# A change to a kernel

A Trainium2 kernel in raw Bass. Each change is traced through the code before it is run; then its result is given, and at the end why.

## The inputs

From the reference program:

~~~python
D_MODEL = 1024
BATCH = 1
SEQ = 512
DEPTH = 2
DEC_BATCH = 8
DEC_SEQ = 1
PAST_LEN = 2048
PAGE_SIZE = 128
N_A = DEPTH // 2
N_B = DEPTH - N_A
PLE_DIM = 256
EPS = 1e-6
GLA_HEADS = 4
GLA_DK = D_MODEL // 2
GLA_DV = D_MODEL
GLA_HK = GLA_DK // GLA_HEADS
GLA_HV = GLA_DV // GLA_HEADS
GATE_RANK = 16
GATE_NORM = 16.0
CHUNK = 64
GLA_IN = 2 * GLA_DK + 2 * GLA_DV + GATE_RANK
SB_HEADS = 16
SB_HD = D_MODEL // SB_HEADS
SB_WIDTH = SB_HEADS * SB_HD
Q_BLOCK = 128
SB_BIAS_INIT = -8.0
kernel_name = 'yoco_gla_stickbreaking_step'
_drawn_inputs = setup_inputs
def setup_inputs(seed: int = 0) -> dict:
    key = jax.random.key(seed)
    ks = jax.random.split(key, 24)
    n_pages = PAST_LEN // PAGE_SIZE
    n_pool = (DEC_BATCH * n_pages * 5) // 4
    def nrm(k, shape, scale=1.0):
        return jax.random.normal(k, shape, jnp.float32) * scale
    perm = jax.random.permutation(ks[5], n_pool)[:DEC_BATCH * n_pages]
    page_table = perm.reshape(DEC_BATCH, n_pages).astype(jnp.int32)
    return {
        'x_prompt': nrm(ks[0], (BATCH, SEQ, D_MODEL)),
        'x_sample': nrm(ks[1], (DEC_BATCH, DEC_SEQ, D_MODEL)),
        'state_gla': nrm(ks[2], (N_A, DEC_BATCH, GLA_HEADS, GLA_HK, GLA_HV), 0.3),
        'cache_k': nrm(ks[3], (n_pool, PAGE_SIZE, SB_HEADS, SB_HD)),
        'cache_v': nrm(ks[4], (n_pool, PAGE_SIZE, SB_HEADS, SB_HD)),
        'page_table': page_table,
        'p_prompt': nrm(ks[6], (DEPTH, BATCH, SEQ, PLE_DIM)),
        'p_sample': nrm(ks[7], (DEPTH, DEC_BATCH, DEC_SEQ, PLE_DIM)),
        'g_pre': 1.0 + nrm(ks[8], (DEPTH, D_MODEL), 0.05),
        'w_ple_gate': nrm(ks[9], (DEPTH, D_MODEL, D_MODEL), D_MODEL ** -0.5),
        'w_ple_up': nrm(ks[10], (DEPTH, PLE_DIM, D_MODEL), 0.5 * PLE_DIM ** -0.5),
        'g_ple': 1.0 + nrm(ks[11], (DEPTH, D_MODEL), 0.05),
        'gla_w_in': nrm(ks[12], (N_A, D_MODEL, GLA_IN), D_MODEL ** -0.5),
        'gla_w_gk2': nrm(ks[13], (N_A, GATE_RANK, GLA_DK), GATE_RANK ** -0.5),
        'gla_b_gk': nrm(ks[14], (N_A, GLA_DK), 0.1),
        'gla_g_out': 1.0 + nrm(ks[15], (N_A, GLA_HV), 0.05),
        'gla_w_out': nrm(ks[16], (N_A, GLA_DV, D_MODEL), 0.5 * GLA_DV ** -0.5),
        'g_kv': 1.0 + nrm(ks[17], (D_MODEL,), 0.05),
        'w_kv': nrm(ks[18], (D_MODEL, 2 * SB_WIDTH), D_MODEL ** -0.5),
        'sb_w_in': nrm(ks[19], (N_B, D_MODEL, 2 * SB_WIDTH), D_MODEL ** -0.5),
        'sb_bias': SB_BIAS_INIT + nrm(ks[22], (N_B, SB_HEADS), 0.3),
        'sb_w_out': nrm(ks[20], (N_B, SB_WIDTH, D_MODEL), 0.5 * SB_WIDTH ** -0.5),
        'g_final': 1.0 + nrm(ks[21], (D_MODEL,), 0.05),
    }
def setup_inputs(seed=0):
    import zlib
    import numpy as np
    out = dict(_drawn_inputs(seed))
    spreads = {}
    factors = {'cache_k': 8.0,
     'cache_v': 7.744,
     'g_ple': 8.0,
     'gla_g_out': 4.168,
     'sb_w_in': 8.0,
     'sb_bias': 8.0,
     'sb_w_out': 7.562}
    for name, (base, spread) in spreads.items():
        noise = np.random.default_rng([zlib.crc32(name.encode()), seed]).standard_normal(out[name].shape)
        drawn = base * np.exp(spread * noise) if base else spread * noise
        out[name] = __import__('jax').numpy.asarray(drawn.astype(out[name].dtype))
    for name, factor in factors.items():
        out[name] = (out[name] * factor).astype(out[name].dtype)
    return out
~~~

## The kernel

This version passes the check below. Parts that the changes do not touch are left out, as marked.

~~~python
import concourse.bass as bass
from concourse import mybir
from contextlib import ExitStack
F32 = mybir.dt.float32
F32R = mybir.dt.float32r
BF16 = mybir.dt.bfloat16
I32 = mybir.dt.int32
ALU = mybir.AluOpType
ACT = mybir.ActivationFunctionType
AX = mybir.AxisListType
P = 128
D = 1024
KT = D // P
NP_TOK = 512
NS = 8
# ... lines 16 to 25 left out
SH, HD = 16, 64
NPG = 16
PAST = P * NPG
NPAGES = NS * NPG
# ... lines 30 to 48 left out
S_BLOCKS = [(name, k) for name, n in S_STAGES for k in range(n)]
S_FIRST = {name: sum(n for _, n in S_STAGES[:i]) for i, (name, _) in enumerate(S_STAGES)}
S_DONE = {name: S_FIRST[name] + n for name, n in S_STAGES}
S_BANK = {"qk": 2, "v": 6, "g": 2, "wo": 5, "up": 6, "ple": 7, "q1": 5}
S_WIDE = S_FIRST["q1"]
NSB = len(S_BLOCKS)
# ... lines 55 to 59 left out
PAGES_THROUGH = {}
_n = 0
for _j in range(PHASES["g1"][0]):
    _n = min(NPAGES, _n + PAGES_AT.get(_j, 0))
    PAGES_THROUGH[_j] = _n
assert _n == NPAGES
FEW = PAGES_THROUGH[PHASES["up0"][0] - 1]
SLOT_OF = [i % 8 if i < S_WIDE else (i - S_WIDE) % 4 for i in range(NSB)]
SLOT_OF += [n % 4 if n < FEW else (4, 5, 6, 0, 1, 2, 3)[(n - FEW) % 7] for n in range(2 * NPAGES)]
SLOT_TURN, SLOT_LAST = [], []
for _e, _s in enumerate(SLOT_OF):
    _before = [i for i in range(_e) if SLOT_OF[i] == _s]
    SLOT_TURN.append(len(_before) + 1)
    SLOT_LAST.append(_before[-1] if _before else None)
QUAD = 4
PAIR_BUF, PAIR_TURN = {}, {}
for _p in range(1, NJOBS // 2):
    _first = PHASES[UNSPLIT[0]][0] // 2
    _native = _first <= _p < PHASES["K"][0] // 2
    PAIR_BUF[_p] = (_p - _first) % 4 if _native else _p % 2
    PAIR_TURN[_p] = sum(b == PAIR_BUF[_p] for b in PAIR_BUF.values())
ZW = NPG * P + SH
ZB = {0: (0, 0), 2: (0, P), 1: (1, 0), 3: (2, 0)}
PSEG = {0: 0, 2: 128, 1: 512, 3: 768}
SEG = {0: 0, 2: 129, 1: 514, 3: 771}
NZ = P * (1 + 2 + 3 + 4)
AB = {0: (3, 0), 1: (4, 0), 3: (4, 384), 2: (1, 256)}
AO = {0: 0, 1: 512, 3: 896, 2: 1024}
def phase_of(job):
    for name, (j0, n, m0) in PHASES.items():
        if j0 <= job < j0 + n:
            return name
    raise ValueError(job)
def tiles_through(job):
    if job < PHASES["q"][0]:
        return 1
    name = phase_of(job)
    j0, _, m0 = PHASES[name]
    return m0 + (job - j0 + 1) * (4 if name[:2] == "up" else 1)
def wide(job):
    return phase_of(job) in WITH_SAMPLES
def unsplit(job):
    return phase_of(job) in UNSPLIT
def splits_through(job):
    return sum(not unsplit(j) for j in range(job + 1))
def pages_at(job):
    return range(PAGES_THROUGH.get(job - 1, 0), PAGES_THROUGH.get(job, NPAGES))
def on_pool(n):
# ... lines 108 to 113 stand in the diff
    return 2 + next(j for j, n in PAGES_THROUGH.items() if n >= (b - 1) * NPG)
QUADS = NPAGES // QUAD
PER_SAMPLE = NPG // QUAD
class Steps:
    def __init__(self, engine, sem):
        self.engine, self.sem, self.n = engine, sem, 0
    def did(self, ins):
        self.n += 1
        ins.then_inc(self.sem, 1)
    def wait(self):
        self.engine.wait_ge(self.sem, self.n)
    def then(self, ins):
        self.did(ins)
        self.wait()
def build(nc, x_prompt, x_sample, state_gla, cache_k, cache_v, page_table, p_prompt, p_sample,
          g_pre, w_ple_gate, w_ple_up, g_ple, gla_w_in, gla_w_gk2, gla_b_gk, gla_g_out, gla_w_out,
          g_kv, w_kv, sb_w_in, sb_bias, sb_w_out, g_final,
          y_prompt, y_sample, st_prompt, st_sample, k_prompt, v_prompt, k_sample, v_sample):
    with ExitStack() as ctx:
        top = [(nc.sbuf_base + 63) // 64 * 64]
        def at(name, shape, dt, offset):
            return nc.alloc_sbuf_tensor_at(name, shape, dt, offset=offset)
        def size(shape, dt=F32):
            n = 2 if dt == BF16 else 4
            for s in shape[1:]:
                n *= s
            return (n + 63) // 64 * 64
        def new(name, shape, dt=F32):
            t = at(name, shape, dt, top[0])
            top[0] += size(shape, dt)
            assert top[0] <= nc.sbuf_usable_end, (name, top[0] - nc.sbuf_usable_end)
            return t
        hT = new("hT", [P, KT, T])
        off_raw = top[0]
        w_raw = new("w_raw", [P, 2, 2048])
        off_split = top[0]
        w_hi = [new(f"w_hi{i}", [P, 1024], F32R) for i in range(2)]
        w_lo = [new(f"w_lo{i}", [P, 1024], F32R) for i in range(2)]
        off_work = top[0]
        work = new("work", [P, 4, T])
        sqacc = new("sqacc", [P, T])
# ... lines 155 to 162 left out
        biasbc = new("biasbc", [P, SH])
        nbiasbc = new("nbiasbc", [P, SH])
        biascol = new("biascol", [P, 1])
        nbiascol = new("nbiascol", [P, 1])
        ptab = new("ptab", [1, NPAGES], I32)
# ... lines 168 to 172 left out
        slot = [new(f"slot{i}", [P, D]) for i in range(4)]
        off_zq = top[0]
        zs = new("zs", [P, ZW])
        zall = at("zall", [P, NPG, P], F32, off_zq)
# ... lines 177 to 240 left out
        slot += [at(f"slot{4 + i}", [P, D], F32, off_slots + (1 + i) % 4 * D * 4) for i in range(4)]
# ... lines 242 to 255 left out
        pp = [ctx.enter_context(nc.psum_tensor(f"pp{i}", [P, 2, 512], F32)) for i in range(4)]
# ... lines 257 to 262 left out
        def S(name):
            if name not in sems:
                sems[name] = ctx.enter_context(nc.semaphore(name))
            return sems[name]
# ... lines 267 to 286 left out
                    w_hi[j % 2][:].rearrange("p (k n) -> p k n", k=k),
                    w_lo[j % 2][:].rearrange("p (k n) -> p k n", k=k))
        def tokens_of(x_set):
            return T if x_set >= 3 else NP_TOK
        def x_parts(n):
            hi, lo = (xa_hi, xa_lo) if X_SETS[n // KT] == "A" else (xb_hi, xb_lo)
            t = tokens_of(n // KT)
            return hi[:, n % KT, 0:t], lo[:, n % KT, 0:t]
        def x_order(n):
            return X_SPLIT.index(n // KT) * KT + n % KT
        def x_whole(n):
            return xn[n // KT][:, n % KT, 0:tokens_of(n // KT)]
        def x_gain(n):
            g0 = X_GAIN[n // KT]
            if g0 is None:
                return None
            c = g0 + (n % 2 if g0 == GOUT else n % KT)
            return gcol[:, c:c + 1]
        def last_tile(name):
            j0, n, _ = PHASES[name]
            return tiles_through(j0 + n - 1)
        def halves(ap):
            return ap.rearrange("p (t n) -> p t n", t=2)
        def by_feature(ap):
            return ap.rearrange("p (v g t) -> p v g t", v=SV, g=GH)
        assert max(map(query_job, range(NS))) < PHASES["g1"][0]
        @block.sync
        def _(sp):
            for r0, n, v in ((0, 16, g_pre), (16, 16, g_ple), (32, 8, g_kv), (GFINAL, 8, g_final),
                             (GOUT, 2, gla_g_out), (BGK, 4, gla_b_gk)):
                flat = v if len(v.shape) == 1 else v.rearrange("a b -> (a b)")
                sp.dma_start(vrows[r0:r0 + n, :], flat.rearrange("(r c) -> r c", c=P)).then_inc(S("vec_in"), 16)
            sp.dma_start(biasrow[0:1, 0:SH], sb_bias).then_inc(S("bias_in"), 16)
            sp.wait_ge(S("s_zero"), 2)
            for g in range(GH):
                sp.dma_start(xs[SW * g:SW * g + NS, :], x_sample[:, 0, g * HV:(g + 1) * HV]).then_inc(S("xs_in"), 16)
            sp.dma_start(psS[0:NS, :], p_sample[0, :, 0, :]).then_inc(S("xs_in"), 16)
            def slot_free(e):
                before = SLOT_LAST[e]
                if before is None:
                    return
# ... lines 328 to 334 stand in the diff
                name, k = S_BLOCKS[i]
                w, c0 = {"qk": (gla_w_in[0], 0), "v": (gla_w_in[0], 1024), "g": (gla_w_in[0], 2048), "wo": (gla_w_out[0], 0),
                         "up": (w_ple_up[0], 0), "ple": (w_ple_gate[0], 0), "q1": (sb_w_in[0], 0)}[name]
                slot_free(i)
                sp.dma_start(slot[SLOT_OF[i]][:], w[k * P:(k + 1) * P, c0:c0 + D]).then_inc(S(f"slot_in{SLOT_OF[i]}"), 16)
            for i in range(S_FIRST["g"]):
                load_block(i)
                if i == 1:
                    sp.dma_start(w2[:, :], gla_w_gk2[0]).then_inc(S("w2_in"), 16)
                    sp.dma_start(ptab[0:1, :], page_table.rearrange("b n -> (b n)").rearrange("(o n) -> o n", o=1)).then_inc(S("ptab_in"), 16)
            sp.wait_ge(S("gcol_t"), 1)
            sp.dma_start(s0[:, :, :], state_gla[0].rearrange("b h k v -> k (b h) v")).then_inc(S("s0_in"), 16)
            for i in range(S_FIRST["g"], NSB):
                load_block(i)
            def load_page(n):
                idx = sp.value_load(ptab[0:1, n % NPAGES:n % NPAGES + 1], min_val=0, max_val=cache_k.shape[0] - 1)
                slot_free(NSB + n)
                s = SLOT_OF[NSB + n]
                src = cache_k if n < NPAGES else cache_v
                sp.dma_start(slot[s][:], src[bass.ds(idx, 1)].rearrange("o t h d -> (o t) (h d)")).then_inc(S(f"slot_in{s}"), 16)
            sp.wait_ge(S("ptab_in"), 16)
            for n in range(2 * NPAGES):
                if n == FEW:
                    sp.wait_ge(S("o_mm"), GH)
                    sp.wait_ge(S("st_out"), 16 * GH)
                load_page(n)
            sp.wait_ge(S("z_p"), SH)
            sp.dma_start(pin1[:, :, :], p_prompt[1, 0].rearrange("(b p) d -> p b d", p=P)).then_inc(S("p1_in"), 16)
            sp.dma_start(ps1[:, :], p_sample[1, :, 0, :]).then_inc(S("p1_in"), 16)
            for k in range(KT):
                sp.wait_ge(S("y_out"), k + 1)
                sp.dma_start(y_prompt[0].rearrange("(b p) d -> p b d", p=P)[:, :, k * P:(k + 1) * P],
                             ystage[:, :, k * P:(k + 1) * P]).then_inc(S("results"), 16)
            sp.dma_start(y_sample[:, 0, :], ysrow[:, :]).then_inc(S("results"), 16)
            sp.wait_ge(S("results"), 16 * (KT + 1))
            sp.wait_ge(S("st_out"), 16 * GH)
            sp.wait_ge(S("ss_out"), 16)
            sp.wait_ge(S("kv_ss"), 16 * 4)
            for e in range(4):
                sp.wait_ge(S(f"k_st{e}"), 16 * KT // 4)
            sp.wait_ge(S("v_st"), 16)
        @block.gpsimd
        def _(pool):
# ... lines 378 to 419 left out
            def multiply_pages(job):
                for n in pages_at(job):
                    if on_pool(n):
                        s = SLOT_OF[NSB + n]
                        pool.wait_ge(S("qb_in"), n // NPG + 1)
                        pool.wait_ge(S(f"slot_in{s}"), 16 * SLOT_TURN[NSB + n])
                        nc.gpsimd.tensor_tensor(slot[s][:], slot[s][:], qb[:, (n // NPG) % 2, :],
                                                ALU.mult).then_inc(S("k_mul_pool"), 1)
# ... lines 428 to 432 left out
            nc.gpsimd.memset(zs[:, NPG * P:ZW], 0.0).then_inc(S("zs_pad"), 1)
            pool.wait_ge(S("a_t"), 4)
            own.then(nc.gpsimd.memset(bmask, 0.0))
            part = bmask.rearrange("p (h d) -> p h d", d=HD)
            own.then(nc.gpsimd.affine_select(out=part, in_=part, compare_op=ALU.not_equal, fill=1.0, base=0,
                                             pattern=[[1, SH], [0, HD]], channel_multiplier=-1))
            own.then(nc.gpsimd.affine_select(out=part, in_=part, compare_op=ALU.not_equal, fill=1.0, base=32,
                                             pattern=[[1, SH], [0, HD]], channel_multiplier=-1))
            own.then(nc.gpsimd.affine_select(out=part, in_=part, compare_op=ALU.not_equal, fill=1.0, base=64,
                                             pattern=[[1, SH], [0, HD]], channel_multiplier=-1))
            nc.gpsimd.affine_select(out=part, in_=part, compare_op=ALU.not_equal, fill=1.0, base=96,
                                    pattern=[[1, SH], [0, HD]], channel_multiplier=-1).then_inc(S("bmask"), 1)
# ... lines 445 to 447 left out
        def _(act):
# ... lines 449 to 479 left out
            def x_hi(n, src):
# ... lines 481 to 484 left out
                else:
                    nc.scalar.activation(dst, src, ACT.Copy, scale=g).then_inc(S("x_hi"), 1)
# ... lines 487 to 504 left out
            def s_square(i, src):
                nc.scalar.activation(sgS[:], src, ACT.Square, accum_out=ssq[:, i:i + 1]).then_inc(S("s_sq"), 1)
# ... lines 507 to 518 left out
            nc.scalar.copy(biasbc[:], sC[:, 416:416 + SH])
            nc.scalar.activation(nbiasbc[:], sC[:, 416:416 + SH], ACT.Copy, scale=-1.0)
            nc.scalar.copy(biascol[:], sC[:, 432:433])
            nc.scalar.activation(nbiascol[:], sC[:, 432:433], ACT.Copy, scale=-1.0).then_inc(S("bias_out"), 1)
            for k in range(KT):
                act.wait_ge(S("x_T"), k + 1)
                x_hi(k, hT[:, k, 0:NP_TOK])
                square(k, hT[:, k, 0:NP_TOK])
            split_hi(0)
            split_hi(1)
            rms(0)
            split_hi(2)
            act.wait_ge(S("s_dz"), 1)
            own.then(nc.scalar.activation(deS[:], dzS[:], ACT.Abs))
            own.then(nc.scalar.activation(deS[:], deS[:], ACT.Exp, scale=-1.0))
            nc.scalar.activation(deS[:], deS[:], ACT.Ln, bias=1.0).then_inc(S("s_ln"), 1)
            split_hi(3)
            act.wait_ge(S("s_dz"), 2)
            nc.scalar.activation(deS[:], dzS[:], ACT.Exp, scale=1 / GATE_NORM).then_inc(S("s_dec"), 1)
            for j in range(4, 8):
                split_hi(j)
            act.wait_ge(S("s_used"), S_DONE["g"])
            act.wait_ge(S("s_rstd"), 1)
            nc.scalar.activation(sgS[:], sA["g"], ACT.Sigmoid, scale=srstd[:, 0:1]).then_inc(S("s_sig"), 1)
            act.wait_ge(S("s_new"), NS * GH)
            act.dma_start(st_sample[0].rearrange("b h k v -> k (b h) v"), s0[:, :, :]).then_inc(S("ss_out"), 16)
            act.wait_ge(S("s_o"), 1)
            act.wait_ge(S("s_gs"), 1)
            own.then(nc.scalar.activation(sgS[:], sB[:, HV:2 * HV], ACT.Square, accum_out=ssq[:, 1:2]))
            s_root(1, ssq[:, 1:2], HV)
            split_hi(8)
            split_hi(9)
            act.wait_ge(S("s_h"), 1)
            s_square(2, xs[:])
            act.wait_ge(S("s_fold"), 2)
            s_root(2, sC[:, 320:321], D)
            split_hi(10)
            act.wait_ge(S("s_used"), S_DONE["up"])
            nc.scalar.copy(upS[:], sA["up"]).then_inc(S("s_up"), 1)
            act.wait_ge(S("s_used"), S_DONE["ple"])
            act.wait_ge(S("s_rstd"), 3)
            nc.scalar.activation(sgS[:], sA["ple"], ACT.Sigmoid, scale=srstd[:, 2:3]).then_inc(S("s_sig"), 1)
            split_hi(11)
            act.wait_ge(S("s_h"), 2)
            s_square(3, xs[:])
            act.wait_ge(S("s_fold"), 3)
            s_root(3, sC[:, 320:321], D)
# ... lines 566 to 573 stand in the diff
                        query_out(b)
            def v_rows(u):
                act.wait_ge(S("v_t"), u + 1)
                if u == 0:
                    act.wait_ge(S("ss_out"), 16)
                nc.scalar.copy(vtok[:, :, u * P:(u + 1) * P], bank[4].rearrange("p (b n) -> p b n", b=TB)).then_inc(S("v_out"), 1)
            def decays_ln(h):
                if h == 0:
                    act.wait_ge(S("s_used"), S_WIDE)
                if h >= 2:
                    act.wait_ge(S("kdec"), h - 1)
                e = gE[h % 2]
                act.wait_ge(S("gk_out"), h + 1)
                own.then(nc.scalar.activation(e[:], gkT[:, h, :], ACT.Abs))
                own.then(nc.scalar.activation(e[:], e[:], ACT.Exp, scale=-1.0))
                nc.scalar.activation(e[:], e[:], ACT.Ln, bias=1.0).then_inc(S("gk_ln"), 1)
            def decays_exp(h):
                act.wait_ge(S("gk_d"), h + 1)
                if h == 0:
                    act.wait_ge(S("ss_out"), 16)
                nc.scalar.activation(dec[:, h, :], gkT[:, h, CH - 1:NP_TOK:CH], ACT.Exp, scale=1 / GATE_NORM)
                nc.scalar.activation(gE[h % 2][:], gkT[:, h, :], ACT.Exp, scale=1 / GATE_NORM)
                own.did(nc.scalar.activation(gD[h % 2][:], gD[h % 2][:], ACT.Exp, scale=1 / GATE_NORM))
                own.wait()
                nc.scalar.activation(gkT[:, h, :], gkT[:, h, :], ACT.Exp, scale=-1 / GATE_NORM).then_inc(S("gk_e"), 1)
            for u in range(1, 8):
                split_hi(PHASES["v"][0] + u + 1)
                v_rows(u - 1)
                if 2 <= u < 2 + GH:
                    decays_exp(u - 2)
                if 1 <= u <= GH:
                    decays_ln(u - 1)
                queries_at(PHASES["v"][0] + u)
            def o_copies(h):
                act.dma_start(st_prompt[0, 0, h], states[:, NCH - 1, :]).then_inc(S("st_out"), 16)
                act.wait_ge(S("o_mm"), h + 1)
                if h:
                    act.wait_ge(S("oss_mm"), h)
                nc.scalar.copy(qT[:, h, :], bank[6])
                nc.scalar.copy(kT[:, h, :], bank[7])
                nc.scalar.activation(work[:, 0, 0:NP_TOK], bank[6], ACT.Square)
                nc.scalar.activation(work[:, 1, 0:NP_TOK], bank[7], ACT.Square).then_inc(S("o_out"), 1)
# ... lines 616 to 619 left out
            for u in range(8):
                h = u // 2
                split_hi(PHASES["g"][0] + u + 1)
                if u == 0:
                    v_rows(7)
                if u >= 2:
                    act.wait_ge(S("silu"), u - 1)
                act.wait_ge(S("evac"), PHASES["g"][2] + u + 1)
                sigmoid_tile(u, gT[:, u, :], work[:, 2 + u % 2, 0:NP_TOK])
                if u % 2 == 0:
                    if h:
                        act.wait_ge(S("st_step"), h * NCH)
                        o_copies(h - 1)
                    act.wait_ge(S("kd_t"), h + 1)
                    nc.scalar.copy(kdtok[:, h % 2].rearrange("p b n -> p (b n)"), bank[4]).then_inc(S("kd_out"), 1)
                elif h:
                    o_rms(h - 1)
                queries_at(PHASES["g"][0] + u)
            act.wait_ge(S("mm"), last_tile("g"))
            act.dma_start(pin0[:, :, :], p_prompt[0, 0].rearrange("(b p) d -> p b d", p=P)).then_inc(S("p_in"), 16)
            act.wait_ge(S("st_step"), GH * NCH)
            o_copies(GH - 1)
            split_hi(PHASES["up0"][0] + 1)
            act.wait_ge(S("pt"), 1)
            nc.scalar.copy(pT_hi[:, 0, :], bank[5]).then_inc(S("pt_hi"), 1)
            o_rms(GH - 1)
            load_pair(PHASES["wo0"][0] // 2 + 1)
            act.wait_ge(S("pt"), 2)
            nc.scalar.copy(pT_hi[:, 1, :], bank[5]).then_inc(S("pt_hi"), 1)
            queries_at(PHASES["up0"][0])
            queries_at(PHASES["up0"][0] + 1)
            act.wait_ge(S("gated"), GH)
            for i in range(KT):
                x_hi(KT + i, gT[:, i, :])
            def loads_at(j):
                if j == PHASES["wo0"][0]:
                    load_pair(j // 2 + 2)
                if j % 2 == 0 and j // 2 + 3 <= PHASES["K"][0] // 2 + 1:
                    load_pair(j // 2 + 3)
            for u in range(8):
                j = PHASES["wo0"][0] + u
                loads_at(j)
# ... lines 662 to 667 stand in the diff
                loads_at(j)
                if u == 0:
                    rms(1)
                act.wait_ge(S("evac"), tiles_through(j))
                sigmoid_tile(8 + u, work[:, 2 + u % 2, 0:NP_TOK], work[:, 2 + u % 2, 0:NP_TOK])
# ... lines 673 to 684 stand in the diff
                dst = V1[:, :, u * P:(u + 1) * P]
                if t == 0:
                    act.wait_ge(S("a_s"), 1)
                if t >= 8:
                    act.wait_ge(S(f"k_st{u % 4}"), 32)
                act.wait_ge(S("kv_t"), t + 1)
                nc.scalar.copy(dst, bank[4].rearrange("p (b n) -> p b n", b=TB))
                if t % 4 == 0 and t:
                    act.wait_ge(S("kv_ss"), 16 * (t // 4))
                nc.scalar.copy(sqacc[0:NS, (t % 4) * P:(t % 4 + 1) * P], bank[5][0:NS, 0:P]).then_inc(S("kv_out"), 1)
                act.wait_ge(S("kv_out"), t + 1)
                if t < 8:
                    act.dma_start(k_prompt[0].rearrange("(b p) h d -> p b (h d)", p=P)[:, :, u * P:(u + 1) * P],
                                  dst).then_inc(S(f"k_st{u % 4}"), 16)
                if t % 4 == 3:
                    out = (k_sample if t < 8 else v_sample)[:, 0].rearrange("b h d -> b (h d)")
                    c0 = (u - 3) * P
                    act.dma_start(out[:, c0:c0 + 512], sqacc[0:NS, 0:512]).then_inc(S("kv_ss"), 16)
                if t == 15:
                    act.dma_start(v_prompt[0].rearrange("(b p) h d -> p b (h d)", p=P), V1[:, :, :]).then_inc(S("v_st"), 16)
            def sample_sigmoids(g):
                act.wait_ge(S("z_t"), g + 1)
                c = slice(g * 512, (g + 1) * 512)
                nc.scalar.activation(scum[:, c], bank[6 + g % 2], ACT.Sigmoid, bias=nbiascol[:], scale=-HD ** -0.5)
                nc.scalar.activation(ssig[:, c], bank[6 + g % 2], ACT.Sigmoid, bias=biascol[:],
                                     scale=HD ** -0.5).then_inc(S("s1_sig"), 1)
            def sample_weights_out(g):
                act.wait_ge(S("a_t"), g + 1)
                nc.scalar.copy(zs[:, g * 512:(g + 1) * 512], bank[6 + g % 2]).then_inc(S("zs_out"), 1)
            def head_sigmoids(h):
                act.wait_ge(S("z_p"), h + 1)
                if h >= 2:
                    act.wait_ge(S("at_t"), h - 1)
                for q in (0, 2, 1, 3):
                    bk, c0 = ZB[q]
                    n = (q + 1) * P
                    nc.scalar.activation(pcum[h % 2][:, SEG[q]:SEG[q] + n], bank[bk][:, c0:c0 + n], ACT.Sigmoid,
                                         bias=nbiasbc[:, h:h + 1], scale=-HD ** -0.5)
                for bk, c0, n in ((0, 0, 512), (1, 512, 256), (2, 768, 512)):
                    last = nc.scalar.activation(psig[h % 2][:, c0:c0 + n], bank[bk][:, 0:n], ACT.Sigmoid,
                                                bias=biasbc[:, h:h + 1], scale=HD ** -0.5)
                last.then_inc(S("sig_p"), 1)
            def head_weights(h):
                act.wait_ge(S("at_t"), h + 1)
                if h:
                    act.wait_ge(S("o_p"), h)
                for bk, b0, c0, n in ((3, 0, 0, 512), (4, 0, 512, 512), (1, 256, 1024, 256)):
                    last = nc.scalar.copy(pat[:, c0:c0 + n], bank[bk][:, b0:b0 + n])
                last.then_inc(S("at_out"), 1)
            for i in range(24):
# ... lines 735 to 740 stand in the diff
                    sigmoid_tile(16 + i, g1T[:, i, :], work[:, 2 + i % 2, :])
                    if i in (1, 2):
                        sample_sigmoids(2 * i - 2)
                        sample_sigmoids(2 * i - 1)
                    if i >= 4:
                        x_hi(4 * KT + 2 * i - 8, hT[:, 2 * i - 8, :])
                        x_hi(4 * KT + 2 * i - 7, hT[:, 2 * i - 7, :])
                    if i in (5, 6):
                        sample_weights_out(2 * i - 10)
                        sample_weights_out(2 * i - 9)
                if 7 <= i < 23:
                    split_hi(j + 1)
                if i >= KV_LAG + 8:
                    kv_tile(i - KV_LAG - 8)
            for t in range(16 - KV_LAG, 16):
                kv_tile(t)
            head_sigmoids(0)
            for h in range(SH):
                if h + 1 < SH:
                    head_sigmoids(h + 1)
                head_weights(h)
            for c in range(2):
                act.wait_ge(S("pt"), 3 + c)
                nc.scalar.copy(pT1_hi[:, c, 0:NP_TOK], bank[4 + c])
                nc.scalar.copy(pT1_hi[:, c, NP_TOK:T], bank[(3, 6)[c]][:, 0:NS]).then_inc(S("pt_hi"), 1)
            act.wait_ge(S("v_used"), NPAGES // QUAD)
            split_hi(PHASES["up1"][0])
            split_hi(PHASES["up1"][0] + 1)
            split_hi(PHASES["wo1"][0])
            act.wait_ge(S("so1_used"), NS)
            for i in range(KT):
                x_hi(5 * KT + i, g1T[:, i, :])
            for u in range(8):
                j = PHASES["wo1"][0] + u
                split_hi(j + 1)
                act.wait_ge(S("evac"), tiles_through(j))
                x_hi(6 * KT + u, hT[:, u, :])
                square(3 * KT + u, hT[:, u, :])
            for u in range(8):
                j = PHASES["ple1"][0] + u
                split_hi(j + 1)
# ... lines 782 to 793 left out
        def _(dve):
# ... lines 795 to 835 left out
            nc.vector.tensor_copy(biasrow[0:1, SH:P].rearrange("o (b h) -> o b h", h=SH),
                                  biasrow[0:1, 0:SH].unsqueeze(1).to_broadcast([1, NS - 1, SH])).then_inc(S("bias_row"), 1)
# ... lines 838 to 884 left out
                                                   bank[4 + h][:, b % 2 * HV:(b % 2 + 1) * HV], ALU.mult, ALU.add).then_inc(S("s_new"), 1)
            q_out(0)
            for h in range(GH):
                dve.wait_ge(S("gk_mm"), h + 1)
                nc.vector.tensor_scalar(gkT[:, h, :], bank[4 + h], gcol[:, BGK + h:BGK + h + 1], None, ALU.add).then_inc(S("gk_out"), 1)
            dve.wait_ge(S("s_dec"), 1)
            dve.wait_ge(S("s0_in"), 16)
            for h in range(GH):
                sample_states(2 * h)
                sample_states(2 * h + 1)
                split_lo(PHASES["q"][0] + h + 2)
                if h < GH - 1:
                    q_out(h + 1)
            dve.wait_ge(S("s_sig"), 1)
            nc.vector.scalar_tensor_tensor(gS[:], sA["g"], srstd[:, 0:1], sgS[:], ALU.mult, ALU.mult).then_inc(S("s_gs"), 1)
            normed(PHASES["k"][0], kT[:, 0, :])
            s_recip(1)
            nc.vector.scalar_tensor_tensor(ogS[:], sB[:, HV:2 * HV], srstd[:, 1:2], gS[:], ALU.mult, ALU.mult).then_inc(S("s_og"), 1)
            split_lo(8)
            normed(PHASES["k"][0] + 1, kT[:, 1, :])
            dve.wait_ge(S("s_t"), 3)
            s_stationary(hsB, GOUT)
            split_lo(9)
            dve.wait_ge(S("s_used"), S_DONE["wo"])
            nc.vector.tensor_tensor(xs[:], xs[:], sA["wo"], ALU.add).then_inc(S("s_h"), 1)
            normed(PHASES["k"][0] + 2, kT[:, 2, :])
            dve.wait_ge(S("s_t"), 4)
            s_stationary(hsA, 16)
            s_recip(2)
            split_lo(10)
            normed(PHASES["k"][0] + 3, kT[:, 3, :])
            dve.wait_ge(S("s_up"), 1)
            dve.wait_ge(S("s_sig"), 2)
            own.then(nc.vector.tensor_tensor(sgS[:], sgS[:], upS[:], ALU.mult))
            nc.vector.tensor_tensor(xs[:], xs[:], sgS[:], ALU.add).then_inc(S("s_h"), 1)
            split_lo(11)
            normed(PHASES["v"][0], work[:, 2, :])
            dve.wait_ge(S("s_t"), 5)
            s_stationary(hsB, 8)
            nc.vector.tensor_copy(hT[:, :, NP_TOK:T].rearrange("p (g v) t -> p v g t", v=SV),
                                  by_feature(sB[:, 0:HV])[:, :, :, 0:NS]).then_inc(S("s_h"), 1)
            s_recip(3)
# ... lines 927 to 932 stand in the diff
                    else:
                        dve.wait_ge(S("qb_in"), b + 1)
                        dve.wait_ge(S(f"slot_in{SLOT_OF[NSB + n]}"), 16 * SLOT_TURN[NSB + n])
                        own.then(nc.vector.tensor_tensor(at, at, qb[:, b % 2, :], ALU.mult))
                    nc.vector.tensor_reduce(zall[:, n % NPG, b * SH:(b + 1) * SH], at.rearrange("p (h d) -> p h d", d=HD),
                                            AX.X, ALU.add).then_inc(S("k_used"), 1)
            def decays_sum(h):
                g = gkT[:, h, :]
                dve.wait_ge(S("gk_ln"), h + 1)
                if h == 0:
                    dve.wait_ge(S("masks"), 1)
                own.then(nc.vector.scalar_tensor_tensor(g, g, 0.0, gE[h % 2][:], ALU.min, ALU.subtract))
                own.then(nc.vector.tensor_tensor_scan(g, chmask[:], g, 0.0, ALU.mult, ALU.add))
                chunks = g.rearrange("p (c n) -> p c n", n=CH)
                nc.vector.tensor_tensor(gD[h % 2][:].rearrange("p (c n) -> p c n", n=CH),
                                        chunks[:, :, CH - 1:CH].to_broadcast([P, NCH, CH]), chunks,
                                        ALU.subtract).then_inc(S("gk_d"), 1)
            def decayed(h):
                dve.wait_ge(S("gk_e"), h + 1)
                nc.vector.tensor_tensor(qT[:, h, :], qT[:, h, :], gE[h % 2][:], ALU.mult)
                nc.vector.tensor_tensor(gkT[:, h, :], gkT[:, h, :], kT[:, h, :], ALU.mult)
                nc.vector.tensor_tensor(kT[:, h, :], kT[:, h, :], gD[h % 2][:], ALU.mult).then_inc(S("kdec"), 1)
            for u in range(1, 8):
                j = PHASES["v"][0] + u
                split_lo(j + 1)
                if u >= 2:
                    dve.wait_ge(S("v_t"), u - 1)
                normed(j, work[:, 2 + u % 2, :])
                if u == 1:
                    dve.wait_ge(S("s_used"), S_DONE["q1"])
                    nc.vector.tensor_scalar(q1L[:], sA["q1"], srstd[:, 3:4], None, ALU.mult).then_inc(S("s_q1"), 1)
                score_pages(j)
                if 3 <= u < 3 + GH:
                    decayed(u - 3)
                if 1 <= u <= GH:
                    decays_sum(u - 1)
            def state_steps(h):
                if h:
                    dve.wait_ge(S("st_out"), 16 * h)
                    dve.wait_ge(S("o_mm"), h)
                for c in range(NCH):
                    kv = chunk_bank(c)
                    if c % 4 == 0:
                        dve.wait_ge(S("kv_mm"), h * NCH + c + 4)
                    if c == 0:
                        ins = nc.vector.tensor_copy(states[:, 0, :], kv)
                    else:
                        dve.wait_ge(S("st_step"), h * NCH + c)
                        ins = nc.vector.scalar_tensor_tensor(states[:, c, :], states[:, c - 1, :],
                                                             dec[:, h, c:c + 1], kv, ALU.mult, ALU.add)
                    ins.then_inc(S("st_step"), 1)
# ... lines 984 to 1011 left out
            def embed_lo(hi, lo, src, done):
                ins = nc.vector.tensor_tensor(lo, src, hi.bitcast(F32), ALU.subtract)
                if done:
                    ins.then_inc(S("p_ready"), 1)
            def up_tiles(j, dst):
                for c in range(4):
                    m = tiles_through(j) - 4 + c
                    dve.wait_ge(S("mm"), m + 1)
                    if wide(j):
                        ins = nc.vector.tensor_copy(halves(dst[c]), pp[m % 2][:, :, 0:H2])
                    else:
                        ins = nc.vector.tensor_copy(dst[c], bank[m % 2])
                    ins.then_inc(S("evac"), 1)
# ... lines 1025 to 1127 left out
            for h in range(SH):
# ... lines 1129 to 1132 left out
                if h + 1 < SH:
# ... lines 1134 to 1136 left out
            gate_pair(SH // 2 - 1)
# ... lines 1138 to 1170 left out
        def _(pe):
# ... lines 1172 to 1182 left out
            def s_rows(name, hs):
                n = dict(S_STAGES)[name]
                out = sA[name]
                for k in range(n):
                    i = S_FIRST[name] + k
                    pe.wait_ge(S(f"slot_in{SLOT_OF[i]}"), 16 * SLOT_TURN[i])
                    w = slot[SLOT_OF[i]]
# ... lines 1190 to 1297 left out
            nc.tensor.matmul(sC[:, 416:416 + SH], ones[0:1, :], biasrow[0:1, 0:SH], start=True, stop=True)
# ... lines 1299 to 1450 left out
                        gla_output(h - 1)
                    gla_scores(h)
                else:
                    if h:
                        gla_square_sum(h - 1)
                    gla_states(h)
                queries_at(PHASES["g"][0] + u)
            def embedded(pin, c, bk):
                for b in range(TB):
                    last = nc.tensor.transpose(bank[bk][:, b * P:(b + 1) * P], pin[:, b, c * P:(c + 1) * P], ident[:])
                return last
            gla_output(GH - 1)
            pe.wait_ge(S("p_in"), 16)
            embedded(pin0, 0, 5).then_inc(S("pt"), 1)
            gla_square_sum(GH - 1)
            pe.wait_ge(S("p_ready"), 1)
            embedded(pin0, 1, 5).then_inc(S("pt"), 1)
            for u in range(2):
                up_product(PHASES["up0"][0] + u, pT_hi, pT_lo, 2)
                queries_at(PHASES["up0"][0] + u)
            for u in range(8):
                product(PHASES["wo0"][0] + u, KT, wait_x=(u == 0))
                if u:
                    add_squares(1, u - 1)
                queries_at(PHASES["wo0"][0] + u)
            for u in range(8):
                product(PHASES["ple0"][0] + u, 2 * KT, wait_x=(u == 0))
                if u == 0:
                    add_squares(1, KT - 1)
                else:
                    add_squares(2, u - 1)
                queries_at(PHASES["ple0"][0] + u)
            for u in range(8):
                product(PHASES["q1"][0] + u, 3 * KT, wait_x=(u == 0))
                if u == 0:
                    add_squares(2, KT - 1)
                queries_at(PHASES["q1"][0] + u)
            def kv_transposes(t):
                pe.wait_ge(S("evac"), PHASES["K"][2] + t + 1)
                if t:
                    pe.wait_ge(S("kv_out"), t)
# ... lines 1492 to 1498 stand in the diff
                for c in range(4):
                    last = nc.tensor.transpose(bank[6 + g % 2][:, c * P:(c + 1) * P], zall[:, g * 4 + c, :], ident[:])
                last.then_inc(S("z_t"), 1)
            def sample_weights_back(g):
                if g == 0:
                    pe.wait_ge(S("a_s"), 1)
                if g >= 2:
                    pe.wait_ge(S("zs_out"), g - 1)
                for c in range(4):
                    j = g * 4 + c
                    last = nc.tensor.transpose(bank[6 + g % 2][:, c * P:(c + 1) * P], ssig[:, j * P:(j + 1) * P], ident[:])
                last.then_inc(S("a_t"), 1)
            def scores(h):
                i, r = h // 2, (h % 2) * HD
                if h:
                    pe.wait_ge(S("sig_p"), h)
                for q in (0, 2, 1, 3):
                    bk, c0 = ZB[q]
                    n = (q + 1) * P
                    nc.tensor.matmul(bank[bk][:, c0 + n - P:c0 + n], identb[:], maskneg[:],
                                     start=(q != 2), stop=False, skip_group_check=True)
                for q in (0, 2, 1, 3):
                    bk, c0 = ZB[q]
                    n = (q + 1) * P
                    last = nc.tensor.matmul(bank[bk][:, c0:c0 + n], q1T[r:r + HD, i, q * P:(q + 1) * P],
                                            K1T[r:r + HD, i, 0:n], start=False, stop=True, skip_group_check=True)
                last.then_inc(S("z_p"), 1)
            def weights_back(h):
                pe.wait_ge(S("a_p"), h + 1)
                if h:
                    pe.wait_ge(S("at_out"), h)
                pe.wait_ge(S("sig_p"), min(h + 2, SH))
                for kb in range(TB):
                    bk, c0 = AB[kb]
                    for q in range(kb, TB):
                        last = nc.tensor.transpose(bank[bk][:, c0 + (q - kb) * P:c0 + (q - kb + 1) * P],
                                                   psig[h % 2][:, PSEG[q] + kb * P:PSEG[q] + (kb + 1) * P], ident[:])
                last.then_inc(S("at_t"), 1)
            def values(h):
                r = (h % 2) * HD
                pe.wait_ge(S("at_out"), h + 1)
                if h >= 2 and h % 2 == 0:
                    pe.wait_ge(S("u1_out"), h // 2)
                for kb in range(TB):
                    n = (TB - kb) * P
                    last = nc.tensor.matmul(bank[5][r:r + HD, kb * P:NP_TOK], V1[:, kb, h * HD:(h + 1) * HD],
# ... lines 1545 to 1547 left out
            def value_quad(m0):
                b, j0 = m0 // NPG, m0 % NPG
                e0 = NSB + NPAGES + m0
                for e in range(e0, e0 + QUAD):
                    pe.wait_ge(S(f"slot_in{SLOT_OF[e]}"), 16 * SLOT_TURN[e])
                if j0 == 0 and b:
                    pe.wait_ge(S("so1_used"), b)
                for t in range(2):
                    for g in range(QUAD):
                        c = (j0 + g) * P + b * SH
                        last = nc.tensor.matmul(pp[3][32 * g:32 * g + 32, t, :], zs[:, c:c + 32],
                                                slot[SLOT_OF[e0 + g]][:, t * 512:(t + 1) * 512],
                                                start=(j0 == 0), stop=(j0 == NPG - QUAD), skip_group_check=True)
# ... lines 1561 to 1588 left out
            for h in range(SH):
                if h + 1 < SH:
# ... lines 1591 to 1643 left out
~~~

## The check

Each version is built for the chip and then run in the instruction-level simulator with its race detector on. The run must end, and the outputs must be finite and agree with the reference within bounds. A version can fail by a data race, a semaphore race, a deadlock, NaN or inf, wrong values, a read of memory that it has not written, or a refusal by the build. The simulator fills memory that was never written with NaN and refuses most reads of bytes that still belong to an earlier tile.

## Change 1, to the kernel above

~~~diff
--- before.py
+++ after.py
@@ -108,6 +108,10 @@
     return all(n - pages[0] < 2 for pages in map(pages_at, PAGES_THROUGH) if n in pages)
 def pool_pages(n):
     return sum(on_pool(i) for i in range(n))
+def on_act(n):
+    return any(len(pages) == 4 and n == pages[0] for pages in map(pages_at, PAGES_THROUGH))
+def summed_by_act(n):
+    return sum(on_act(i) for i in range(n))
 def query_job(b):
     if b < 2:
         return PHASES["v"][0] + 2
@@ -328,7 +332,11 @@
                 if before < NSB:
                     sp.wait_ge(S("s_used"), before + 1)
                 elif before < NSB + NPAGES:
-                    sp.wait_ge(S("k_used"), before - NSB + 1)
+                    n = before - NSB
+                    if on_act(n):
+                        sp.wait_ge(S("k_act"), summed_by_act(n + 1))
+                    else:
+                        sp.wait_ge(S("k_used"), n + 1 - summed_by_act(n + 1))
                 else:
                     sp.wait_ge(S("v_used"), (before - NSB - NPAGES) // QUAD + 1)
             def load_block(i):
@@ -566,8 +574,17 @@
             def query_out(b):
                 act.wait_ge(S("qb_mm"), b + 1)
                 if b >= 2:
-                    act.wait_ge(S("k_used"), (b - 1) * NPG)
+                    act.wait_ge(S("k_used"), (b - 1) * NPG - summed_by_act((b - 1) * NPG))
                 nc.scalar.copy(qb[:, b % 2, :].rearrange("p (t n) -> p t n", t=2), pp[1][:, :, :]).then_inc(S("qb_in"), 1)
+            def sum_page(job):
+                for n in filter(on_act, pages_at(job - 1)):
+                    act.wait_ge(S("k_mul_pool"), pool_pages(n + 1))
+                    b = n // NPG
+                    for h in range(SH):
+                        part = slot[SLOT_OF[NSB + n]][:, h * HD:(h + 1) * HD]
+                        ins = nc.scalar.activation(part, part, ACT.Copy,
+                                                   accum_out=zall[:, n % NPG, b * SH + h:b * SH + h + 1])
+                    ins.then_inc(S("k_act"), 1)
             def queries_at(j):
                 for b in range(NS):
                     if query_job(b) == j:
@@ -662,6 +679,7 @@
                 act.wait_ge(S("evac"), tiles_through(j))
                 x_hi(2 * KT + u, hT[:, u, 0:NP_TOK])
                 square(KT + u, hT[:, u, 0:NP_TOK])
+                sum_page(j)
                 queries_at(j)
             for u in range(8):
                 j = PHASES["ple0"][0] + u
@@ -673,12 +691,14 @@
                 act.wait_ge(S("h_new"), u + 1)
                 x_hi(3 * KT + u, hT[:, u, :])
                 square(2 * KT + u, hT[:, u, :])
+                sum_page(j)
                 queries_at(j)
             for u in range(8):
                 j = PHASES["q1"][0] + u
                 loads_at(j)
                 if u == 0:
                     rms(2)
+                sum_page(j)
                 queries_at(j)
             def kv_tile(t):
                 u = t % 8
@@ -735,6 +755,7 @@
                 j = PHASES["g1"][0] + i
                 if i < 8:
                     loads_at(j)
+                    sum_page(j)
                     act.wait_ge(S("evac"), tiles_through(j))
                     if i >= 2:
                         act.wait_ge(S("silu"), 8 + i - 1)
@@ -927,6 +948,8 @@
             def score_pages(job, part=0, parts=1):
                 pages = pages_at(job - 1)
                 for n in pages[len(pages) * part // parts:len(pages) * (part + 1) // parts]:
+                    if on_act(n):
+                        continue
                     at, b = slot[SLOT_OF[NSB + n]][:], n // NPG
                     if on_pool(n):
                         dve.wait_ge(S("k_mul_pool"), pool_pages(n + 1))
@@ -1492,7 +1515,8 @@
                 token_major(K1T[:, t, :] if t < 8 else work[:, 2 + t % 2, :], S("kv_t"))
             def sample_scores_back(g):
                 if g == 0:
-                    pe.wait_ge(S("k_used"), NPAGES)
+                    pe.wait_ge(S("k_used"), NPAGES - summed_by_act(NPAGES))
+                    pe.wait_ge(S("k_act"), summed_by_act(NPAGES))
                     pe.wait_ge(S("r_sqrt"), 3)
                 if g >= 2:
                     pe.wait_ge(S("s1_sig"), g - 1)
~~~

### Trace

1. Hunks, in diff order.
 - `on_act(n)` and `summed_by_act(n)` are new. They pick the first page of every job that has exactly four pages.
 - `slot_free`: a K page's slot is released by `k_act` for an ACT page, otherwise by `k_used` less the ACT pages.
 - `query_out`: the `k_used` threshold drops by the ACT pages.
 - `sum_page(job)` is new on the scalar engine: 16 in-place `activation` copies on `slot[...]`, each with `accum_out` into one `zall` column, then `k_act` +1.
 - Calls of `sum_page(j)` are added in the wo0, ple0 and q1 loops, and in the g1 loop under `if i < 8:`.
 - `score_pages` on the vector engine skips ACT pages.
 - `sample_scores_back(0)` waits on both semaphores.

2. Selection. `on_pool` takes pages with `n - pages[0] < 2`, so in a job with pages a..a+3, pages a and a+1 are multiplied by the pool engine. Page a is also the ACT page, so `k_mul_pool >= pool_pages(n + 1)` covers its multiply. The job sizes (`PAGES_AT`) are left out. Is any job four pages long? The 24 jobs of wo0, ple0 and q1 carry most of 128 pages, and the diff is built around such jobs. The number and place of them cannot be read from the printed lines. A four-page job earlier than the one just before wo0 would not be summed by ACT; that depends on the unseen table.

3. `k_used` counts. The vector engine steps through pages in ascending order and increments once for each page that is not on ACT. After page n, when n is not an ACT page, the count is n + 1 - summed_by_act(n + 1), which is the value in `slot_free`. For an ACT page the k_act value is summed_by_act(n + 1), the ordinal of that page. With ACT pages at, say, 40 and 44, page 44 gives 2 and page 45 gives 46 - 2 = 44. Both thresholds agree.

4. Operands. `part` is [128, 64] F32 in SBUF and the accumulator output is a [128, 1] column of `zall` in SBUF. The scalar engine may read and write SBUF, and the same accumulator form is used in `s_square`. Each in-place element is read and written by the same instruction. The column `b * SH + h` with h 0..15 is the set that the vector engine's `tensor_reduce` fills for the same page. This closes legality.

5. `query_out(b)` overwrites `qb[:, b % 2]`. Could the pool still be reading sample b-2's query for an ACT page that `k_used` no longer counts? `query_job(b)` is at least two jobs after the one that reaches page (b-1)*16, and `sum_page` one job after it waits for the pool's multiply of that ACT page on the scalar queue. The overwrite is issued later on that queue, behind that wait. This suspicion closes.

6. In the wo0, ple0 and q1 loops, job j sums `pages_at(j - 1)`, so each page is summed once, one job after it is loaded. The last q1 job's pages are due at job G = `PHASES["g1"][0]`, which the call at i = 0 does: `pages_at(G - 1)` = range(PAGES_THROUGH[G-2], PAGES_THROUGH[G-1]) = range(.., 128).

7. The g1 calls continue up to i = 7. The table is filled by `for _j in range(PHASES["g1"][0])`, so its last key is G-1, with value 128. The function is `range(PAGES_THROUGH.get(job - 1, 0), PAGES_THROUGH.get(job, NPAGES))`.
 - i = 1: `pages_at(G)` = range(get(G-1) = 128, get(G, 128) = 128), which is empty.
 - i = 2: `pages_at(G + 1)` = range(get(G, 0) = 0, get(G+1, 128) = 128), which is all pages, 0 to 127.
 - i = 7: `pages_at(G + 6)` gives range(0, 128) again.
 So from i = 2 to i = 7 the scalar engine repeats the sums of every ACT page, six times over.

8. Does anything hold those repeats back or make them harmless? Their only wait is `act.wait_ge(S("k_mul_pool"), pool_pages(n + 1))`, long met. They read and write `slot[SLOT_OF[NSB + n]]`. Those slots were released on the first sum: SP passes `slot_free` on `k_act` or `k_used` and issues `sp.dma_start(slot[s][:], src[...])` for V pages. That DMA's write and the repeated activation's read and write touch the same bytes, and ACT waits on no `slot_in` semaphore. The Trainium skill's architecture overview says engines run in parallel and synchronise only through semaphores, so nothing orders the pair. A data race follows.

9. The other target is `zall`. After `sample_scores_back(0)` has passed its waits, PE transposes `zall[:, g * 4 + c, :]` for g = 0..3. ACT at i = 2 rewrites `zall` columns before it calls `sample_sigmoids(2)` and `(3)`, and at that point has only waited for `z_t` 2 (from i = 1). The transposes of groups 2 and 3 are unordered with it. `zall` also shares `off_zq` with `zs`: at i = 5 and 6 `sample_weights_out` fills `zs`, and the repeats at i = 6 and 7 overwrite columns of these weights, which `value_quad` uses. Values would be wrong as well.

10. `k_act` climbs past its total with the repeats. The increments come from one engine in order, and PE's threshold is the total of the first round, reached at i = 0. No wait starves, so the build and the run should get as far as the unordered accesses.

11. Weighing. The counts, operands and query buffer close. The g1 calls at i = 2..7 fall outside the table and expand to all pages, so slots being refilled by V-page DMAs, and `zall` being read by PE, are touched without order. This needs only one four-page job to exist. The wrong values come from the same accesses and the race detector should meet the conflict first. A hang from a four-page job before wo0 is the remaining alternative, resting on an unseen table. The forecast is a data race.

Verdict before the run: it fails with a data race (chance of passing: 4 in 100).

### Result

The version failed with a data race.

~~~text
RaceCondition: Single-core race (core 0)
READ(slot3_80) without proper synchronization with prior op WRITE(slot3_80) that updates slot_in3 to 448, but this READ only waited on slot_in3 >= 432. The prior op is SDMA packets on HWDGE queue of SP (qSPDynamicHW) engines 0,1,2,3,4,5,6,7,8,9,10,11,12,13,14,15 (#195 on engine 0).
Prior Instruction I-2235 :  SP DMACopy out=[dt.float32@slot3_80_set:[[1024, 128], [1, 1024]], R64[SP_bcreg0_lo:SP_bcreg0_hi]] in=[dt.float32@in_cache_v_dram_set:R[SP_tmp_2233][[1024, 128], [1, 1024]], R64[SP_bcreg0_lo:SP_bcreg0_hi]] queue=qSPDynamicHW mode=Copy oob_is_err=True cce_op=AluOpType.bypass single_packet=False ant_dge_precooked=True  update:S[slot_in3]+=16
Current Instruction I-5400 : ACT Activation wait:S[k_mul_pool]>=31 out=[dt.float32@slot3_80_set:[[1024, 128], [1, 64]], dt.float32@zall_82_set+32:[[2048, 128], [1, 1]]] in=[dt.float32@slot3_80_set:[[1024, 128], [1, 64]], 0, 1, 0] func=ActivationFunctionType.Copy 
~~~

## Trying a fix

Steps 7 and 8 found it. The output zall+32 names page 32 (sample 2, head 0). The ACT repeat in slot3 knows slot_in3 >= 432, while SP's V-page DMA raises it to 448. The out-of-table call of sum_page has to stop after i = 0.

~~~diff
--- before.py
+++ after.py
@@ -756,5 +756,6 @@
                 if i < 8:
                     loads_at(j)
-                    sum_page(j)
+                    if i == 0:
+                        sum_page(j)
                     act.wait_ge(S("evac"), tiles_through(j))
                     if i >= 2:
~~~

Job G keeps its call, so the last q1 pages are still summed and k_act reaches the total that PE awaits. The repeats at i = 2 to 7 vanish, in the slots and in zall. ACT had passed z_t at i = 1, which needs that total, so no four-page job before wo0 was missed. The remaining risk is a fault in left-out lines, such as a k_used threshold or a buffer sharing zall's bytes; a pass is likely. Chance of passing: 90 in 100.

The patched version passed the check.

The pass confirms that the g1 calls after i = 0 were the fault and that `k_act` still reaches the total that PE awaits; the patched version was not run on a chip. The patch cures the fault and gives up nothing: the call at i = 1 was empty, and the later ones summed no new page. `pages_at` is another place to mend, with an empty range for jobs past the table's last key plus one.

## Why change 1 failed

The deciding rule is in the code: the `.get` defaults in `pages_at` are right only up to one job past the table's last key. The other half is from the Trainium skill's architecture overview, by which engines synchronise only through semaphores. Before the change the scalar engine touched no K page in a slot. A chip would be harmed: the in-place copy can put stale bytes over V pages, and the accumulator output rewrites `zall`, whose bytes `zs` shares.

The trace in hindsight. The forecast was right, and steps 7 and 8 decided it; both hold.

Step 2's open doubt, whether a four-page job exists, is settled: page 32 is an ACT page. Its remark that the 24 jobs carry most of the pages rests on the left-out `PAGES_AT`, as does "reached at i = 0" in step 10, which holds as "by i = 0". The hang that step 11 kept as an alternative, from a four-page job before wo0, is ruled out: the patched version sums each ACT page only through the calls up to i = 0, and its run ends.

Step 9's second fault, the rewriting of `zall` and `zs`, comes from the same repeated calls, and the patched version does not have it.

To carry over. When a change calls a schedule lookup with defaults, such as `.get(job - 1, 0)` and `.get(job, NPAGES)`, from a further loop, evaluate it for the first trips past the table's last key, where an expected empty range can become the full one.
